# A change to a kernel

A Trainium2 kernel in raw Bass. Each change is traced through the code before it is run; then its result is given, and at the end why.

## The inputs

From the reference program:

~~~python
D_MODEL = 1024
BATCH = 1
SEQ = 512
DEPTH = 2
CHUNK = 64
Q_BLOCK = 128
N_MIXERS = 2
N_CONV_LAYERS = (DEPTH + 1) // 2
N_ATTN_LAYERS = DEPTH // 2
CONV_WIDTH = 31
N_HEADS = 8
HEAD_DIM = D_MODEL // N_HEADS // 2
V_DIM = 2 * HEAD_DIM
N_GROUPS = 4
EXPERTS_PER_GROUP = 8
N_EXPERTS = N_GROUPS * EXPERTS_PER_GROUP
TOP_K = 2
D_EXPERT = D_MODEL // 2
ROW_BLOCK = 256
EPS = 1e-6
kernel_name = "hybrid_conv_diffattn_hmoe"
_drawn_inputs = setup_inputs
def setup_inputs(seed: int = 0) -> dict:
    key = jax.random.key(seed)
    ks = iter(jax.random.split(key, 32))
    f32 = jnp.float32
    def nrm(shape, scale):
        return jax.random.normal(next(ks), shape, f32) * scale
    def gain(shape):
        return 1.0 + nrm(shape, 0.02)
    D, NC, NA = D_MODEL, N_CONV_LAYERS, N_ATTN_LAYERS
    return {
        "x": nrm((BATCH, SEQ, D), 1.0),
        "norm1_g": gain((DEPTH, D)),
        "norm2_g": gain((DEPTH, D)),
        "conv_w_in": nrm((NC, D, 2 * D), D ** -0.5),
        "conv_b_in": nrm((NC, 2 * D), 0.02),
        "conv_dw": nrm((NC, CONV_WIDTH, D), CONV_WIDTH ** -0.5),
        "conv_dw_b": nrm((NC, D), 0.02),
        "conv_ln_g": gain((NC, D)),
        "conv_ln_b": nrm((NC, D), 0.02),
        "conv_w_out": nrm((NC, D, D), D ** -0.5),
        "conv_b_out": nrm((NC, D), 0.02),
        "attn_w_qkv": nrm((NA, D, 3 * D), D ** -0.5),
        "attn_q_g": gain((NA, HEAD_DIM)),
        "attn_k_g": gain((NA, HEAD_DIM)),
        "attn_lq1": nrm((NA, HEAD_DIM), 0.1),
        "attn_lk1": nrm((NA, HEAD_DIM), 0.1),
        "attn_lq2": nrm((NA, HEAD_DIM), 0.1),
        "attn_lk2": nrm((NA, HEAD_DIM), 0.1),
        "attn_subln_g": gain((NA, V_DIM)),
        "attn_w_o": nrm((NA, D, D), D ** -0.5),
        "moe_w_grp": nrm((DEPTH, D, N_GROUPS), D ** -0.5),
        "moe_b_grp": nrm((DEPTH, N_GROUPS), 0.01),
        "moe_w_exp": nrm((DEPTH, D, N_EXPERTS), D ** -0.5),
        "moe_b_exp": nrm((DEPTH, N_EXPERTS), 0.01),
        "moe_w1": nrm((DEPTH, N_EXPERTS, D, D_EXPERT), D ** -0.5),
        "moe_w3": nrm((DEPTH, N_EXPERTS, D, D_EXPERT), D ** -0.5),
        "moe_w2": nrm((DEPTH, N_EXPERTS, D_EXPERT, D), D_EXPERT ** -0.5),
    }
def setup_inputs(seed=0):
    import zlib
    import numpy as np
    out = dict(_drawn_inputs(seed))
    spreads = {}
    factors = {'attn_q_g': 4.045,
     'attn_k_g': 3.078,
     'attn_lq1': 5.234,
     'attn_subln_g': 2.832,
     'moe_b_grp': 8.0,
     'moe_b_exp': 3.95}
    for name, (base, spread) in spreads.items():
        noise = np.random.default_rng([zlib.crc32(name.encode()), seed]).standard_normal(out[name].shape)
        drawn = base * np.exp(spread * noise) if base else spread * noise
        out[name] = __import__('jax').numpy.asarray(drawn.astype(out[name].dtype))
    for name, factor in factors.items():
        out[name] = (out[name] * factor).astype(out[name].dtype)
    return out
~~~

## The kernel

This version passes the check below. Parts that the changes do not touch are left out, as marked.

~~~python
import math
from contextlib import ExitStack
import concourse.bass as bass
from concourse import mybir
F32 = mybir.dt.float32
F16 = mybir.dt.float16
BF16 = mybir.dt.bfloat16
I32 = mybir.dt.int32
ALU = mybir.AluOpType
ACT = mybir.ActivationFunctionType
AX = mybir.AxisListType
P = 128
D = 1024
T = 512
NT = T // P
NC = D // P
EPS = 1e-6
TAPS = 31
TAP_BUFS = 3
# ... lines 20 to 23 left out
GROUPS = 4
PER_GROUP = 8
EXPERTS = GROUPS * PER_GROUP
D_EXPERT = 512
ROUTES = GROUPS + EXPERTS
# ... lines 29 to 37 left out
LAYERS = 2
MIX_UNITS = (6, 8)
MOE_UNITS = 3 * EXPERTS
FIRST = (0, MIX_UNITS[0] + MOE_UNITS)
ROUTE_LOADS = 16 * (12 + 6 * LAYERS)
LAMBDA_INIT = 0.8 - 0.6 * math.exp(-0.3 * 1)
def trunk(nc, x, norm1_g, norm2_g, conv_w_in, conv_b_in, conv_dw, conv_dw_b, conv_ln_g, conv_ln_b,
# ... lines 45 to 52 left out
    with ctx:
        x_res = sb("x_res", [P, NT, D])
        hT = sb("hT", [P, NC, T])
# ... lines 56 to 60 left out
        ident = sb("ident", [P, P])
        ones = sb("ones", [P, P])
# ... lines 63 to 70 left out
        eps = sb("eps", [P, 1])
# ... lines 72 to 75 left out
        norm_g = sb("norm_g", [P, 2 * LAYERS, NC])
        w_route = sb("w_route", [P, LAYERS, NC, ROUTES])
        b_route = sb("b_route", [1, LAYERS, ROUTES])
        chan = sb("chan", [P, NC, TAPS + 5])
# ... lines 80 to 84 left out
        gain_sb = sb("gain_sb", [P, LAYERS, NC])
# ... lines 86 to 90 left out
        banks2 = [ctx.enter_context(nc.psum_tensor(f"banks{2 * i}_{2 * i + 1}", [P, 2, 512], F32)) for i in range(4)]
        bank = [banks2[i // 2][:, i % 2, :] for i in range(8)]
        xn_dram = [nc.dram_tensor(f"xn_dram{l}", [2 * T, D // 2], F32, kind="Internal").ap() for l in range(LAYERS)]
        y_dram = [nc.dram_tensor(f"y_dram{l}", [2 * ASSIGN, D // 2], F32, kind="Internal").ap() for l in range(LAYERS)]
        def small_at(a, n=1):
            return small[:, a:a + n]
        ssq, std, rstd = small_at(0, NT), small_at(4, NT), small_at(8, NT)
        consts_ready, params_loaded, x_loaded = sem("consts_ready"), sem("params_loaded"), [sem(f"x_loaded{t}") for t in range(NT)]
        gain_loaded, route_loaded = sem("gain_loaded"), sem("route_loaded")
# ... lines 100 to 103 left out
        ssq_done, std_done, xn_done = sem("ssq_done"), sem("std_done"), sem("xn_done")
        xt_ready, xt_taken = sem("xt_ready"), sem("xt_taken")
        x_done = sem("x_done")
# ... lines 107 to 111 left out
        xn_stored, logits_ready, exp_in, exp_done = sem("xn_stored"), sem("logits_ready"), sem("exp_in"), sem("exp_done")
# ... lines 113 to 123 left out
        main = [{n: sem(f"{n}_main{l}") for n in names} for l in range(LAYERS)]
        over = [{n: sem(f"{n}_over{l}") for n in names} for l in range(LAYERS)]
        xe_loaded = [[sem(f"xe_loaded{l}_{s}") for s in range(2)] for l in range(LAYERS)]
        y_stored = [[sem(f"y_stored{l}_{s}") for s in range(2)] for l in range(LAYERS)]
        over_xe = [sem(f"over_xe{l}") for l in range(LAYERS)]
        over_y = [sem(f"over_y{l}") for l in range(LAYERS)]
        over_w = [sem(f"over_w{l}") for l in range(LAYERS)]
        over_w2 = [sem(f"over_w2{l}") for l in range(LAYERS)]
        at_copied = [sem(f"at_copied{l}") for l in range(LAYERS)]
        at_copied_over = [sem(f"at_copied_over{l}") for l in range(LAYERS)]
# ... lines 134 to 150 left out
        def w_chunks(n):
            return unit(n).rearrange("p (c n) -> p c n", c=NC)
        xn = area1[:].rearrange("p (t f) -> p t f", t=NT)
        sq_ct = area1[:].rearrange("p (c t) -> p c t", c=NC)
        uT = area2[:].rearrange("p (c t) -> p c t", c=NC)
        chan_rows = area3[0:TAPS + 5, 0:D]
        b_out = area3[0:1, 3072:3072 + D]
# ... lines 158 to 174 left out
        lg = r2(0, NT * ROUTES).rearrange("p (t r) -> p t r", t=NT)
# ... lines 176 to 211 left out
        junk = scratch[:, 4608:5632]
        pairs = [(h, b) for h in range(HEADS) for b in range(NT)]
        score = banks2[0]
        qk_bank = [bank[2], bank[3]]
        ss_bank = bank[4][:, 0:4 * NT]
        rs_bank = [bank[4], bank[1]]
        v_bank, aT_bank, o_bank = bank[5], bank[6], bank[7]
# ... lines 219 to 233 left out
        N_PRE = (0, 2)
        N_MOE = (1, 3)
        @block.sync
        def _(sp):
            def load_unit(dst, halves, done):
                for h in range(2):
                    sp.dma_start(dst[h], halves[h]).then_inc(done, 16)
# ... lines 241 to 244 left out
            def mix_unit(n, src):
                load_unit(chunk_halves(unit(n)), src, unit_loaded[n % RING])
            def moe_weights(l, freed, meanwhile):
                n0 = FIRST[l] + MIX_UNITS[l]
# ... lines 249 to 253 left out
                def load_expert_unit(i, s):
                    src = expert_units(i * 2 + s // 3)[s % 3]
                    load_unit(flat_halves(unit(n0 + s)), src, unit_loaded[(n0 + s) % RING])
# ... lines 257 to 266 left out
                def over_tile(j):
                    e = sp.value_load(ctl[0:1, bass.ds(j + 1, 1)], min_val=0, max_val=EXPERTS - 1)
                    for k, w in enumerate(expert_units(e)):
                        load_unit(flat_halves(unit(n0 + MOE_UNITS + k)), w, over_w[l] if k < 2 else over_w2[l])
# ... lines 271 to 280 left out
            for t in range(NT):
                sp.dma_start(x_res[:, t, :], x[0, t * P:(t + 1) * P, :]).then_inc(x_loaded[t], 16)
                if t == 0:
                    sp.dma_start(norm_g[:, 0, :], norm1_g[0].rearrange("(h p j) -> p h j", h=2, j=4)).then_inc(gain_loaded, 16)
            mix_unit(0, cols_dram(w_in, 0))
            mix_unit(1, cols_dram(w_in, D))
# ... lines 287 to 290 left out
            sp.dma_start(b_out, conv_b_out).then_inc(params_loaded, 16)
            mix_unit(2, cols_dram(w_in, 512))
            mix_unit(3, cols_dram(w_in, D + 512))
            for n in range(2):
                mix_unit(4 + n, rows_dram(w_out, n * 512))
            for n, g in ((1, norm2_g[0]), (2, norm1_g[1]), (3, norm2_g[1])):
                sp.dma_start(norm_g[:, n, :], g.rearrange("(h p j) -> p h j", h=2, j=4)).then_inc(route_loaded, 16)
            for s, (lo, vec) in enumerate(((0, attn_q_g), (64, attn_q_g), (0, attn_k_g), (64, attn_k_g))):
                sp.dma_start(qk_g[lo:lo + 64, s // 2:s // 2 + 1], vec[0].rearrange("(p o) -> p o", o=1)).then_inc(route_loaded, 16)
            sp.dma_start(sub_g[:], attn_subln_g[0].rearrange("(p o) -> p o", o=1)).then_inc(route_loaded, 16)
            for s, vec in enumerate((attn_lq1, attn_lk1, attn_lq2, attn_lk2)):
                sp.dma_start(lam_in[:, s, :], vec.to_broadcast([P, HEAD_DIM])).then_inc(route_loaded, 16)
            for l in range(LAYERS):
                for h in range(2):
                    rows = lambda w: w[l].rearrange("(h p j) n -> p h j n", h=2, j=4)[:, h]
                    sp.dma_start(w_route[:, l, 4 * h:4 * h + 4, 0:GROUPS], rows(moe_w_grp)).then_inc(route_loaded, 16)
                    sp.dma_start(w_route[:, l, 4 * h:4 * h + 4, GROUPS:ROUTES], rows(moe_w_exp)).then_inc(route_loaded, 16)
                sp.dma_start(b_route[:, l, 0:GROUPS], moe_b_grp[l:l + 1, :]).then_inc(route_loaded, 16)
                sp.dma_start(b_route[:, l, GROUPS:ROUTES], moe_b_exp[l:l + 1, :]).then_inc(route_loaded, 16)
            n0 = FIRST[1]
            w_qkv, w_o = attn_w_qkv[0], attn_w_o[0]
            qkv_cols = (0, D, 2 * D, 512, D + 512, 2 * D + 512)
            done = main[0]
            def last_qkv():
                for n in range(3, 6):
                    sp.wait_ge(done["up_ready" if n < 5 else "y_ready"], EXPERTS)
                    mix_unit(n0 + n, cols_dram(w_qkv, qkv_cols[n]))
# ... lines 318 to 321 left out
            for n in range(3):
                mix_unit(n0 + n, cols_dram(w_qkv, qkv_cols[n]))
            sp.wait_ge(qk_ready, 8)
            for n in range(2):
                mix_unit(n0 + 6 + n, rows_dram(w_o, n * 512))
            moe_weights(1, [(v_ready, 4), (qk_ready, 15), (qk_ready, 16), (v_ready, 8)] + [(mix_ready, 16)] * 2,
                        lambda: None)
            for t in range(NT):
                sp.wait_ge(x_done, 12 + t + 1)
                sp.dma_start(out[0, t * P:(t + 1) * P, :], x_res[:, t, :]).then_inc(out_stored, 16)
            sp.wait_ge(out_stored, 16 * NT)
        @block.gpsimd
        def _(pool):
            g = nc.gpsimd
            linked = [0]
            def link(ins):
                linked[0] += 1
                ins.then_inc(pool_chain, 1)
                pool.wait_ge(pool_chain, linked[0])
            link(g.memset(ones[:], 1.0))
            link(g.memset(eps[:], EPS))
# ... lines 343 to 358 left out
            link(g.memset(ident[:], 0.0))
            link(g.affine_select(out=ident[:], in_=ident[:], compare_op=ALU.not_equal, fill=1.0, base=0,
# ... lines 361 to 366 left out
            for ct in range(NC):
                for w in range(1, POOL_TAPS):
# ... lines 369 to 372 left out
                    g.tensor_tensor(pacc[ct % 2], pacc[ct % 2], tap[(k - 1) % TAP_BUFS], ALU.add).then_inc(tap_added, 1)
# ... lines 374 to 422 left out
                g.memset(step_count[:, 0:1], 0.0).then_inc(moe_over, 1)
            moe_rows(0)
            moe_rows(1)
        @block.scalar
        def _(act):
            a = nc.scalar
            linked = [0]
            def link(ins):
                linked[0] += 1
# ... lines 432 to 446 stand in the diff
            act.wait_ge(chan_taken, 1)
            def gate(ct):
                act.wait_ge(glu_ready, ct + 1)
                a.activation(sg[ct % 2], bank[2 * (ct % 2) + 1][:], ACT.Sigmoid,
                             bias=chan[:, ct, TAPS + 4:TAPS + 5]).then_inc(gate_done, 1)
            gate(0)
            for ct in range(NC):
                act.wait_ge(u_done, ct + 1)
                if ct >= 2:
                    act.wait_ge(conv_done, ct - 1)
                for w in range(POOL_TAPS):
                    k = ct * (POOL_TAPS - 1) + w - 1
                    dst = pacc[ct % 2] if w == 0 else tap[k % TAP_BUFS]
                    if w >= 1 and k >= TAP_BUFS:
                        act.wait_ge(tap_added, k - TAP_BUFS + 1)
                    a.activation(dst, u_buf[ct % 2][:, w:w + T], ACT.Copy, scale=chan[:, ct, w:w + 1]).then_inc(tap_made, 1)
                    if w == POOL_TAPS // 2 and ct + 1 < NC:
                        gate(ct + 1)
                if ct >= 1:
                    squares(ct - 1)
            squares(NC - 1)
            act.wait_ge(ln_var, 1)
            a.activation(ln_r, ln_t, ACT.Sqrt, bias=eps[:]).then_inc(ln_std, 1)
            for ct in range(NC):
                act.wait_ge(ln_x, ct + 1)
                a.activation(uT[:, ct, :], uT[:, ct, :], ACT.Silu, bias=chan[:, ct, TAPS + 2:TAPS + 3],
# ... lines 473 to 480 stand in the diff
                act.wait_ge(exp_in, 2 * l + 1)
                a.activation(g_exp, g_dif, ACT.Exp).then_inc(exp_done, 1)
                act.wait_ge(exp_in, 2 * l + 2)
                a.activation(v4(4), v4(3), ACT.Exp).then_inc(exp_done, 1)
            def silu_of(sems, s, e1):
                act.wait_ge(sems["up_ready"], e1)
                a.activation(s_sb[s][SLOTS:P, :], bank[2 + s][0:SLOTS, :], ACT.Silu).then_inc(sems["silu_done"], 1)
            def take_y(sems, s, e1):
                act.wait_ge(sems["y_ready"], e1)
                a.activation(y_sb[s], bank[6 + s][:], ACT.Copy).then_inc(sems["y_taken"], 1)
# ... lines 491 to 503 left out
                    with act.Fori(0, n_over) as j:
                        silu_of(over[l], 0, j + 1)
                        take_y(over[l], 0, j + 1)
                for s in range(2):
                    act.wait_ge(y_stored[l][s], 16 * (EXPERTS // 2))
                act.wait_ge(moe_over, l + 1)
                for t in range(NT):
                    act.dma_start(y_in[t], y_dram[l][4 * t * P:4 * (t + 1) * P, :].rearrange("(p r) f -> p (r f)", r=4)
                                  ).then_inc(y_loaded[t], 16)
# ... lines 513 to 519 stand in the diff
                act.wait_ge(qk_ready, 2 * h + c + 1)
                a.activation(qk_sqb[c], qk_bank[c][:], ACT.Square).then_inc(qk_sq, 1)
                if h >= 1:
                    act.wait_ge(qk_done, 2 * h - 1 + c)
                a.activation(qk_g_sb[c], qk_bank[c][:], ACT.Copy, scale=qk_g[:, c:c + 1]).then_inc(qk_scaled, 1)
            def take_v(h):
                act.wait_ge(v_ready, h + 1)
                if h >= 2:
                    act.wait_ge(o_ready, 4 * (h - 1))
                a.activation(vh[h % 2].rearrange("p b f -> p (b f)"), v_bank[:], ACT.Copy).then_inc(v_done, 1)
            def probabilities(i):
# ... lines 531 to 535 left out
                for c in range(2):
                    a.activation(p_sb[i % 3][:, c, 0:W], score[:, c, 0:W], ACT.Exp, bias=mx[:, i, c:c + 1],
                                 accum_out=ps[:, i, c:c + 1]).then_inc(p_done, 1)
            def o_squares(h):
                for b in range(NT):
# ... lines 541 to 544 left out
                    a.activation(o_junk, oh[h % 2][:, b, :], ACT.Square, accum_out=o_ssq[:, i:i + 1]).then_inc(o_sq, 1)
# ... lines 546 to 551 left out
            for h, g, e in attention_steps():
# ... lines 553 to 572 left out
                if e is not None:
                    act.wait_ge(o_sq, NT * (e + 1))
                    cols = slice(NT * e, NT * (e + 1))
                    a.activation(o_std[:, cols], o_ssq[:, cols], ACT.Sqrt, bias=eps[:], scale=1.0 / P).then_inc(on_std, 1)
                if h is not None:
                    act.wait_ge(qk_ss, 2 * (h + 1))
                    a.activation(qk_std, ss_bank, ACT.Sqrt, bias=eps[:], scale=1.0 / HEAD_DIM).then_inc(qk_root, 1)
            route(1)
            act.wait_ge(lists_done, 2)
            experts(1)
        @block.vector
        def _(dve):
            v = nc.vector
            linked = [0]
            def link(ins):
# ... lines 588 to 612 stand in the diff
            v.memset(small_at(20), 0.0).then_inc(chan_taken, 1)
            def gated(ct):
                ub = u_buf[ct % 2]
                dve.wait_ge(gate_done, ct + 1)
                if ct >= 2:
                    dve.wait_ge(tap_made, (ct - 1) * POOL_TAPS)
                v.scalar_tensor_tensor(ub[:, PAD:PAD + T], bank[2 * (ct % 2)][:], chan[:, ct, TAPS + 3:TAPS + 4], sg[ct % 2],
                                       ALU.add, ALU.mult).then_inc(u_done, 1)
            gated(0)
            for ct in range(NC):
                ub = u_buf[ct % 2]
                dve.wait_ge(u_done, ct + 1)
                sums = (uT[:, ct, :], acc2)
                k0 = tap_count[0]
                for k, w in enumerate(range(POOL_TAPS, TAPS)):
# ... lines 628 to 630 left out
                    if k < 2:
                        ins = v.tensor_scalar(acc, ub[:, w:w + T], chan[:, ct, w:w + 1],
                                              chan[:, ct, TAPS:TAPS + 1] if k == 0 else 0.0, ALU.mult, ALU.add)
                    else:
                        ins = v.scalar_tensor_tensor(acc, ub[:, w:w + T], chan[:, ct, w:w + 1], acc, ALU.mult, ALU.add)
                    ins.then_inc(dve_taps, 1)
                tap_count[0] += TAPS - POOL_TAPS
                if ct + 1 < NC:
                    gated(ct + 1)
                dve.wait_ge(dve_taps, tap_count[0])
                link(v.tensor_tensor(uT[:, ct, :], uT[:, ct, :], acc2, ALU.add))
                dve.wait_ge(tap_added, (ct + 1) * (POOL_TAPS - 1))
                v.tensor_tensor(uT[:, ct, :], uT[:, ct, :], pacc[ct % 2], ALU.add).then_inc(conv_done, 1)
            dve.wait_ge(stats_ready, 1)
            link(v.tensor_scalar(ln_mu, bank[4][:], 1.0 / D, None, ALU.mult))
            link(v.tensor_tensor(ln_t, ln_mu, ln_mu, ALU.mult))
            link(v.scalar_tensor_tensor(ln_t, bank[5][:], 1.0 / D, ln_t, ALU.mult, ALU.subtract))
            v.tensor_scalar(ln_t, ln_t, 0.0, None, ALU.max).then_inc(ln_var, 1)
            dve.wait_ge(ln_std, 1)
            link(v.reciprocal(ln_r, ln_r))
            for ct in range(NC):
                link(v.tensor_tensor(uT[:, ct, :], uT[:, ct, :], ln_mu, ALU.subtract))
                v.tensor_tensor(uT[:, ct, :], uT[:, ct, :], ln_r, ALU.mult).then_inc(ln_x, 1)
            def add_mix(l):
                for t in range(NT):
                    for n in range(2):
# ... lines 657 to 670 stand in the diff
                grp = lg[:, :, 0:GROUPS]
                iota_g = iota_exp[:, 0:GROUPS].unsqueeze(1).to_broadcast([P, NT, GROUPS])
                iota_e = iota_exp[:].unsqueeze(1).to_broadcast([P, NT, EXPERTS])
                link(v.tensor_reduce(v4(0), grp, AX.X, ALU.max))
                link(v.tensor_tensor(g_dif, grp, bt(v4(0), GROUPS), ALU.subtract))
                v.tensor_scalar(g_eq, g_dif, 0.0, None, ALU.is_ge).then_inc(exp_in, 1)
                dve.wait_ge(exp_in, 2 * l + 1)
                link(v.tensor_scalar(g_cand, g_eq, -99.0, 99.0, ALU.mult, ALU.add))
                link(v.tensor_tensor(g_cand, g_cand, iota_g, ALU.add))
                link(v.tensor_reduce(v4(1), g_cand, AX.X, ALU.min))
                link(v.tensor_tensor(g_eq, iota_g, bt(v4(1), GROUPS), ALU.is_equal))
                link(v.tensor_scalar(g_eq, g_eq, BIG, -BIG, ALU.mult, ALU.add))
                for t in range(NT):
                    link(v.tensor_tensor(sel[:, t, :].rearrange("p (g e) -> p g e", g=GROUPS),
                                         lg[:, t, GROUPS:ROUTES].rearrange("p (g e) -> p g e", g=GROUPS),
                                         bt(g_eq[:, t, :], PER_GROUP), ALU.add))
                for k in range(2):
# ... lines 688 to 690 left out
                    link(v.tensor_scalar(tmp, tmp, -99.0, 99.0, ALU.mult, ALU.add))
                    link(v.tensor_tensor(tmp, tmp, iota_e, ALU.add))
                    link(v.tensor_reduce(v8(0)[:, k * NT:(k + 1) * NT], tmp, AX.X, ALU.min))
                    link(v.tensor_tensor(pick[k], iota_e, bt(v8(0)[:, k * NT:(k + 1) * NT], EXPERTS), ALU.is_equal))
                    if k == 0:
                        link(v.tensor_scalar(tmp, pick[0], -BIG, None, ALU.mult))
                        link(v.tensor_tensor(sel, sel, tmp, ALU.add))
                v.tensor_tensor(both, pick[0], pick[1], ALU.add).then_inc(picks_done, 1)
                v.tensor_tensor(v4(3), v4(5), v4(2), ALU.subtract).then_inc(exp_in, 1)
                dve.wait_ge(exp_done, 2 * l + 1)
                link(v.tensor_reduce(v4(6), g_exp, AX.X, ALU.add))
                dve.wait_ge(exp_done, 2 * l + 2)
                link(v.tensor_scalar(v4(7), v4(4), 1.0, None, ALU.add))
                link(v.tensor_tensor(v4(6), v4(6), v4(7), ALU.mult))
                link(v.reciprocal(gates[:, 0, :], v4(6)))
                link(v.tensor_tensor(gates[:, 1, :], gates[:, 0, :], v4(4), ALU.mult))
                dve.wait_ge(ranks_ready, l + 1)
                link(v.tensor_copy(rank, bank[4][:, 0:P].rearrange("p (t e) -> p t e", t=NT)))
                link(v.tensor_copy(count, bank[4][:, P:P + EXPERTS]))
                cmp_e = cmp.rearrange("p (e s) -> p e s", s=STEPS)
                link(v.tensor_tensor(cmp_e, bt(count, STEPS), steps[:].unsqueeze(1).to_broadcast([P, EXPERTS, STEPS]), ALU.is_gt))
                link(v.tensor_reduce(tiles_e, cmp_e, AX.X, ALU.add))
                link(v.tensor_tensor_scan(tiles_inc, ones[:, 0:EXPERTS], tiles_e, 0.0, ALU.mult, ALU.add))
                link(v.tensor_tensor(tiles_base, tiles_inc, tiles_e, ALU.subtract))
                oc = over_cmp[0:1, :].rearrange("p (j e) -> p j e", e=EXPERTS)
                link(v.tensor_tensor(oc, tiles_inc[0:1, :].unsqueeze(1).to_broadcast([1, OVER, EXPERTS]),
                                     iota_tile[0:1, 0:OVER].unsqueeze(2).to_broadcast([1, OVER, EXPERTS]), ALU.is_le))
                link(v.tensor_reduce(over_e[0:1, 1:OVER + 1], oc, AX.X, ALU.add))
                link(v.tensor_copy(over_e[0:1, 0:1], tiles_inc[0:1, EXPERTS - 1:EXPERTS]))
                link(v.tensor_scalar(ctl[:], over_e[0:1, :], float(EXPERTS), None, ALU.min))
                for k in range(2):
                    link(v.tensor_tensor(tmp, rank, pick[k], ALU.mult))
                    link(v.tensor_reduce(v8(1)[:, k * NT:(k + 1) * NT], tmp, AX.X, ALU.add))
                    link(v.tensor_tensor(tmp, pick[k], tiles_base.unsqueeze(1).to_broadcast([P, NT, EXPERTS]), ALU.mult))
                    link(v.tensor_reduce(v8(2)[:, k * NT:(k + 1) * NT], tmp, AX.X, ALU.add))
                cmp_a = cmp[:, 0:2 * NT * STEPS].rearrange("p (a s) -> p a s", s=STEPS)
                link(v.tensor_tensor(cmp_a, bt(v8(1), STEPS), steps[:].unsqueeze(1).to_broadcast([P, 2 * NT, STEPS]), ALU.is_ge))
                link(v.tensor_reduce(v8(3), cmp_a, AX.X, ALU.add))
                link(v.scalar_tensor_tensor(v8(4), v8(3), -float(SLOTS), v8(1), ALU.mult, ALU.add))
                link(v.tensor_scalar(v8(0), v8(0), 99.0, None, ALU.add))
                link(v.scalar_tensor_tensor(v8(5), v8(3), float(EXPERTS - 1), v8(2), ALU.add, ALU.add))
                link(v.tensor_tensor(v8(5), v8(5), v8(0), ALU.subtract))
                link(v.scalar_tensor_tensor(v8(5), v8(3), 0.0, v8(5), ALU.is_gt, ALU.mult))
                link(v.tensor_tensor(v8(5), v8(5), v8(0), ALU.add))
                link(v.tensor_tensor(hot_slot, iota_slot[:].unsqueeze(1).to_broadcast([P, 2 * NT, P]), bt(v8(4), P), ALU.is_equal))
                link(v.tensor_tensor(hot_tile, iota_tile[:].unsqueeze(1).to_broadcast([P, 2 * NT, TILES]), bt(v8(5), TILES), ALU.is_equal))
                v.tensor_tensor(hot_tile, hot_tile, bt(assign1[:].rearrange("p k t -> p (k t)"), TILES), ALU.mult).then_inc(hot_done, 1)
                dve.wait_ge(lists_ready, l + 1)
                link(v.tensor_scalar(list_pad, bank[4][:, 256:256 + TILES], 0.0, FAR, ALU.is_equal, ALU.mult))
                link(v.tensor_scalar(list_f, bank[4][:, 256:256 + TILES], 2.0, half_m2[:], ALU.mult, ALU.add))
                link(v.tensor_tensor(rows_out[:], list_f, list_pad, ALU.add))
# ... lines 742 to 744 left out
            def take_xT(l, sems, s, e1):
                n = N_MOE[l]
                dve.wait_ge(sems["xT_ready"], e1)
                v.tensor_tensor(xeT[s].rearrange("p j h k -> p (j h) k"),
                                bank[s][:].rearrange("p (c k) -> p c k", k=SLOTS),
                                gain_jh[n], ALU.mult).then_inc(sems["xT_taken"], 1)
            def hidden(sems, s, e1):
                dve.wait_ge(sems["silu_done"], e1)
                v.tensor_tensor(h_sb[s], s_sb[s][SLOTS:P, :], bank[2 + s][SLOTS:P, :], ALU.mult).then_inc(sems["h_done"], 1)
                dve.wait_ge(sems["hid_ready"], e1)
                v.tensor_copy(hidT[s].rearrange("p j k -> p (j k)"), bank[4 + s][:, 0:256]).then_inc(sems["hid_taken"], 1)
            gain_jh = {}
            for l in range(LAYERS):
                n = N_MOE[l]
                g8 = gain_sb[:, l, :]
                gain_jh[n] = g8.unsqueeze(2).to_broadcast([P, NC, SLOTS])
            def experts(l):
# ... lines 762 to 765 left out
                            take_xT(l, m, 1 - s, i * 2 + (s + 2))
                        hidden(m, s, i * 2 + (s + 1))
                take_xT(l, m, 0, 1)
                with dve.Fori(0, EXPERTS // 2 - 1) as i:
                    pair(i, False, False)
                pair(EXPERTS // 2 - 1, False, True)
                n_over = dve.value_load(ctl[0:1, 0:1], min_val=0, max_val=OVER)
                with dve.If(n_over > 0):
                    with dve.Fori(0, n_over) as j:
# ... lines 775 to 780 stand in the diff
                                                     x_res[:, t, :], ALU.mult, ALU.add)
                        if k == 0:
                            link(ins)
                        else:
                            ins.then_inc(x_done, 1)
            dve.wait_ge(route_loaded, ROUTE_LOADS)
            for l in range(LAYERS):
                link(v.tensor_copy(gain_sb[:, l, :].rearrange("p (j h) -> p j h", h=2),
                                   norm_g[:, 2 * l + 1, :].rearrange("p (h j) -> p j h", h=2)))
# ... lines 790 to 795 stand in the diff
                link(v.tensor_tensor(lam_in[:, 2 * c, :], lam_in[:, 2 * c, :], lam_in[:, 2 * c + 1, :], ALU.mult))
                ins = v.tensor_reduce(lam_t[:, c:c + 1], lam_in[:, 2 * c, :], AX.X, ALU.add)
                if c == 0:
# ... lines 799 to 805 stand in the diff
            def maxima(i):
                W = P * (pairs[i][1] + 1)
                dve.wait_ge(s_ready, i + 1)
                v.tensor_reduce(mx[:, i, :], score[:, :, 0:W], AX.X, ALU.max, negate=True).then_inc(m_done, 1)
            def combine(i):
                W = P * (pairs[i][1] + 1)
                dve.wait_ge(p_done, 2 * i + 2)
                v.reciprocal(o_r[:, i:i + 1], ps[:, i, 0:1])
                link(v.reciprocal(r1c[:, i:i + 1], ps[:, i, 1:2]))
                link(v.tensor_scalar(r1c[:, i:i + 1], ps[:, i, 0:1], r1c[:, i:i + 1], neg_lam, ALU.mult, ALU.mult))
                if i >= 2:
                    dve.wait_ge(aT_ready, i - 1)
                v.scalar_tensor_tensor(a_sb[i % 2][:, 0:W], p_sb[i % 3][:, 1, 0:W], r1c[:, i:i + 1],
                                       p_sb[i % 3][:, 0, 0:W], ALU.mult, ALU.add).then_inc(a_done, 1)
            def take_o(i):
                h, b = pairs[i]
                dve.wait_ge(o_ready, i + 1)
                v.tensor_scalar(oh[h % 2][:, b, :], o_bank[:, 0:P], o_r[:, i:i + 1], None, ALU.mult).then_inc(o_done, 1)
            def norm_qk(h, c):
                dve.wait_ge(qk_rs_ready, 2 * h + c + 1)
                v.tensor_tensor((qT, kT)[c][h % 2], qk_g_sb[c], rs_bank[c][:], ALU.mult).then_inc(qk_done, 1)
            for h, g, e in attention_steps():
# ... lines 828 to 840 left out
                if h is not None:
                    dve.wait_ge(qk_root, h + 1)
                    link(v.reciprocal(qk_rs, qk_std))
                    for c in range(2):
                        v.tensor_copy(qk_rs_wide[c].rearrange("p (k f) -> p k f", f=HEAD_DIM),
                                      qk_rs[:, 2 * NT * c:2 * NT * (c + 1)].unsqueeze(2).to_broadcast([P, 2 * NT, HEAD_DIM])
                                      ).then_inc(qk_rec, 1)
                if e is not None:
                    dve.wait_ge(on_std, e + 1)
                    cols = slice(NT * e, NT * (e + 1))
                    link(v.reciprocal(o_rn[:, cols], o_std[:, cols]))
                    v.tensor_tensor(oh[e % 2], oh[e % 2], o_rn[:, cols].unsqueeze(2).to_broadcast([P, NT, P]),
                                    ALU.mult).then_inc(on_done, 1)
# ... lines 854 to 856 left out
                    take_o(i + 3)
                if h is not None:
                    norm_qk(h, 1)
                if e is not None:
                    dve.wait_ge(oT_ready, e + 1)
                    v.tensor_scalar(oT[:, e, :], aT_bank[:], sub_g[:], None, ALU.mult).then_inc(oT_done, 1)
            add_mix(1)
            route(1)
            experts(1)
# ... lines 866 to 888 stand in the diff
                last = nc.tensor.transpose(bank[5][:, ct * R:(ct + 1) * R], chan_rows[:, ct * P:(ct + 1) * P], ident[0:R, 0:R])
            last.then_inc(chan_ready, 1)
            def stats(ct):
                pe.wait_ge(sq_done, ct + 1)
                mm(bank[4][:], ones[:], uT[:, ct, :], start=ct == 0, stop=ct == NC - 1)
                return mm(bank[5][:], ones[:], sq_ct[:, ct, :], start=ct == 0, stop=ct == NC - 1)
            pe.wait_ge(xt_taken, 8)
            pe.wait_ge(chan_taken, 1)
            for ct in range(NC):
# ... lines 898 to 903 left out
                project(bank[2 * (ct % 2)][:], w_chunks(ua), hT, cols)
                last = project(bank[2 * (ct % 2) + 1][:], w_chunks(ug), hT, cols)
                last.then_inc(glu_ready, 1)
                if ct >= 3:
                    stats(ct - 3)
            stats(NC - 3)
            stats(NC - 2)
            stats(NC - 1).then_inc(stats_ready, 1)
            def mix_out(l, n0, src, bias):
                for n in range(2):
                    loaded(pe, n0 + n)
# ... lines 915 to 943 stand in the diff
                        mm(bank[4][:, t * EXPERTS:(t + 1) * EXPERTS], ones16[:] if u < t else before16[:], both[:, u, :],
                           start=u == 0, stop=u == t)
                for u in range(NT):
                    last = mm(bank[4][:, P:P + EXPERTS], ones16[:], both[:, u, :], start=u == 0, stop=u == NT - 1)
                last.then_inc(ranks_ready, 1)
                pe.wait_ge(hot_done, l + 1)
                for a in range(2 * NT):
                    last = mm(bank[4][:, 256:256 + TILES], hot_slot[:, a, :], hot_tile[:, a, :], start=a == 0, stop=a == 2 * NT - 1)
                last.then_inc(lists_ready, 1)
            def rows_T(sems, s):
                for j in range(4):
                    last = nc.tensor.transpose(bank[s][:, j * P:(j + 1) * P], xe[s][:, j:j + 509:4], ident[:])
                last.then_inc(sems["xT_ready"], 1)
            def up(sems, s, w1u, w3u, e1):
                pe.wait_ge(sems["xT_taken"], e1)
                w1c, w3c = w_chunks(w1u), w_chunks(w3u)
                for h in range(2):
                    for j in range(4):
                        c = 4 * h + j
                        for q, w in ((0, w1c), (1, w3c)):
                            last = mm(bank[2 + s][q * SLOTS:(q + 1) * SLOTS, :], xeT[s][:, j, h, :], w[:, c, :],
                                      start=c == 0, stop=c == NC - 1)
                return last
            def hid_T(sems, s, e1):
                pe.wait_ge(sems["h_done"], e1)
                alone(pe)
                for j in range(4):
                    last = nc.tensor.transpose(bank[4 + s][:, j * SLOTS:(j + 1) * SLOTS], h_sb[s][:, j:j + 509:4],
                                               ident[0:SLOTS, 0:SLOTS])
                last.then_inc(sems["hid_ready"], 1)
            def down(sems, s, w2u, e1):
                pe.wait_ge(sems["hid_taken"], e1)
                w2c = unit(w2u).rearrange("p (j n) -> p j n", j=4)
                for j in range(4):
                    for q in range(2):
                        last = mm(bank[6 + s][q * SLOTS:(q + 1) * SLOTS, :], hidT[s][:, j, :], w2c[:, j, q * 512:(q + 1) * 512],
                                  start=j == 0, stop=j == 3)
                return last
            def experts(l):
                m = main[l]
                n0 = FIRST[l] + MIX_UNITS[l]
                def pair(i, first, last_pair):
                    for s in range(2):
                        w1u, w3u, w2u = n0 + 3 * s, n0 + 3 * s + 1, n0 + 3 * s + 2
# ... lines 988 to 1006 left out
                n1 = n0 + MOE_UNITS
                with pe.If(n_over > 0):
                    with pe.Fori(0, n_over) as j:
                        o = over[l]
                        pe.wait_ge(over_xe[l], j * 16 + 16)
                        rows_T(o, 0)
                        pe.wait_ge(over_w[l], j * 64 + 64)
                        up(o, 0, n1, n1 + 1, j + 1).then_inc(o["up_ready"], 1)
# ... lines 1015 to 1024 stand in the diff
                u = n0 + 3 * (h // 4) + c
                if half == 0:
                    loaded(pe, u)
                    if h >= 1:
                        pe.wait_ge(qk_scaled, 2 * h - 1 + c)
                for k in range(4 * half, 4 * half + 4):
                    last = mm(qk_bank[c][:], w_chunks(u)[:, k, (h % 4) * P:(h % 4 + 1) * P], hT[:, k, :], start=k == 0, stop=k == NC - 1)
                if half == 1:
                    last.then_inc(qk_ready, 1)
            def sum_squares(h, c):
# ... lines 1035 to 1037 left out
                for t in range(NT):
                    k = 2 * (NT * c + t)
                    last = mm(ss_bank[:, k:k + 2], qk_sqb[c][:, t * P:(t + 1) * P], halves[:, 0:HEAD_DIM + 1:HEAD_DIM],
                              start=True, stop=True)
                last.then_inc(qk_ss, 1)
            def spread_rs(h, c):
# ... lines 1044 to 1046 left out
                for t in range(NT):
                    last = mm(rs_bank[c][:, t * P:(t + 1) * P], qk_rs_wide[c][:, t * P:(t + 1) * P], ident[:], start=True, stop=True)
                last.then_inc(qk_rs_ready, 1)
            def v_half(h, half):
                u = n0 + 3 * (h // 4) + 2
# ... lines 1052 to 1055 left out
                for t in (2 * half, 2 * half + 1):
                    for k in range(NC):
                        last = mm(v_bank[:, t * P:(t + 1) * P], hT[:, k, t * P:(t + 1) * P],
                                  w_chunks(u)[:, k, (h % 4) * P:(h % 4 + 1) * P], start=k == 0, stop=k == NC - 1)
                if half == 1:
                    last.then_inc(v_ready, 1)
            def scores(i):
# ... lines 1063 to 1068 left out
                for c in range(2):
                    lo, hi = c * HEAD_DIM, (c + 1) * HEAD_DIM
                    mm(score[:, c, 0:W], qT[h % 2][lo:hi, b * P:(b + 1) * P], kT[h % 2][lo:hi, 0:W], start=True, stop=False,
                       skip_group_check=True)
                for c in range(2):
                    last = mm(score[:, c, W - CHUNK:W], mask_row[:], mask_col[:], start=False, stop=True,
                              skip_group_check=True)
                last.then_inc(s_ready, 1)
            def transposed(i):
# ... lines 1078 to 1083 left out
                for k in range(b + 1):
                    last = nc.tensor.transpose(aT_bank[:, k * P:(k + 1) * P], a_sb[i % 2][:, k * P:(k + 1) * P], ident[:])
                last.then_inc(aT_ready, 1)
            def weighted(i):
# ... lines 1088 to 1093 left out
                for k in range(b + 1):
                    last = mm(o_bank[:, 0:P], aT[i % 2][:, k * P:(k + 1) * P], vh[h % 2][:, k, :], start=k == 0, stop=k == b)
                last.then_inc(o_ready, 1)
            def output_T(e):
# ... lines 1098 to 1100 left out
                for b in range(NT):
                    last = nc.tensor.transpose(aT_bank[:, b * P:(b + 1) * P], oh[e % 2][:, b, :], ident[:])
# ... lines 1103 to 1142 left out
            mix_out(1, n0 + 6, oT, False)
# ... lines 1144 to 1149 left out
def kernel(**inputs):
# ... lines 1151 to 1159 left out
    args.append(nc.dram_tensor("out_x", (1, T, D), F32, kind="ExternalOutput").ap())
    trunk(nc, *args)
    return run_bass_kernel_spmd(nc, [arrays], core_ids=[0]).results[0]["out_x"]
~~~

## The check

Each version is built for the chip and then run in the instruction-level simulator with its race detector on. The run must end, and the outputs must be finite and agree with the reference within bounds. A version can fail by a data race, a semaphore race, a deadlock, NaN or inf, wrong values, a read of memory that it has not written, or a refusal by the build. The simulator fills memory that was never written with NaN and refuses most reads of bytes that still belong to an earlier tile.

## Change 1, to the kernel above

~~~diff
--- before.py
+++ after.py
@@ -432,15 +432,15 @@
                 ins.then_inc(act_chain, 1)
                 act.wait_ge(act_chain, linked[0])
             act.wait_ge(consts_ready, 1)
-            def norm_stats(n):
-                for t in range(NT):
-                    if n == 0:
-                        act.wait_ge(x_loaded[t], 16)
-                    else:
-                        act.wait_ge(x_done, 4 * (n - 1) + t + 1)
-                    link(a.activation(junk, x_res[:, t, :], ACT.Square, accum_out=ssq[:, t:t + 1]))
-                    a.activation(std[:, t:t + 1], ssq[:, t:t + 1], ACT.Sqrt, bias=eps[:], scale=1.0 / D).then_inc(std_done, 1)
-            norm_stats(N_PRE[0])
+            def norm_stats(n, t):
+                if n == 0:
+                    act.wait_ge(x_loaded[t], 16)
+                else:
+                    act.wait_ge(x_done, 4 * (n - 1) + t + 1)
+                link(a.activation(junk, x_res[:, t, :], ACT.Square, accum_out=ssq[:, t:t + 1]))
+                a.activation(std[:, t:t + 1], ssq[:, t:t + 1], ACT.Sqrt, bias=eps[:], scale=1.0 / D).then_inc(std_done, 1)
+            for t in range(NT):
+                norm_stats(N_PRE[0], t)
             def squares(ct):
                 act.wait_ge(conv_done, ct + 1)
                 a.activation(sq_ct[:, ct, :], uT[:, ct, :], ACT.Square).then_inc(sq_done, 1)
@@ -473,8 +473,8 @@
                              scale=chan[:, ct, TAPS + 1:TAPS + 2]).then_inc(ln_done, 1)
             def route(l):
                 n = N_MOE[l]
-                norm_stats(n)
                 for t in range(NT):
+                    norm_stats(n, t)
                     act.wait_ge(xn_done, 4 * n + t + 1)
                     act.dma_start(xn_dram[l][2 * t * P:2 * (t + 1) * P, :].rearrange("(p h) f -> p h f", h=2),
                                   xn[:, t, :].rearrange("p (h f) -> p h f", h=2)).then_inc(xn_stored, 16)
@@ -513,7 +513,8 @@
             route(0)
             act.wait_ge(lists_done, 1)
             experts(0)
-            norm_stats(N_PRE[1])
+            for t in range(NT):
+                norm_stats(N_PRE[1], t)
             act.wait_ge(lam_sum, 1)
             a.activation(lam_t[:, 2:4], lam_t[:, 0:2], ACT.Exp).then_inc(lam_exp, 1)
             def qk_square(h, c):
@@ -588,25 +589,24 @@
                 linked[0] += 1
                 ins.then_inc(dve_chain, 1)
                 dve.wait_ge(dve_chain, linked[0])
-            def build_hT(n):
-                def take(t):
-                    for h in range(2):
-                        m = 8 * n + 2 * t + h
-                        dve.wait_ge(xt_ready, m + 1)
-                        v.tensor_tensor(hT[:, 4 * h:4 * h + 4, t * P:(t + 1) * P],
-                                        bank[6 + h][:].rearrange("p (j t) -> p j t", j=4),
-                                        norm_g[:, n, 4 * h:4 * h + 4].unsqueeze(2).to_broadcast([P, 4, P]),
-                                        ALU.mult).then_inc(xt_taken, 1)
-                for t in range(NT):
-                    dve.wait_ge(std_done, 4 * n + t + 1)
-                    link(v.reciprocal(rstd[:, t:t + 1], std[:, t:t + 1]))
-                    v.tensor_scalar(xn[:, t, :], x_res[:, t, :], rstd[:, t:t + 1], None, ALU.mult).then_inc(xn_done, 1)
-                    if t >= 1:
-                        take(t - 1)
-                take(NT - 1)
+            def normalise(n, t):
+                dve.wait_ge(std_done, 4 * n + t + 1)
+                link(v.reciprocal(rstd[:, t:t + 1], std[:, t:t + 1]))
+                v.tensor_scalar(xn[:, t, :], x_res[:, t, :], rstd[:, t:t + 1], None, ALU.mult).then_inc(xn_done, 1)
+            def take_hT(n, t):
+                for h in range(2):
+                    dve.wait_ge(xt_ready, 8 * n + 2 * t + h + 1)
+                    v.tensor_tensor(hT[:, 4 * h:4 * h + 4, t * P:(t + 1) * P],
+                                    bank[6 + h][:].rearrange("p (j t) -> p j t", j=4),
+                                    norm_g[:, n, 4 * h:4 * h + 4].unsqueeze(2).to_broadcast([P, 4, P]),
+                                    ALU.mult).then_inc(xt_taken, 1)
             dve.wait_ge(consts_ready, 1)
             dve.wait_ge(gain_loaded, 16)
-            build_hT(N_PRE[0])
+            for t in range(NT):
+                normalise(N_PRE[0], t)
+                if t >= 1:
+                    take_hT(N_PRE[0], t - 1)
+            take_hT(N_PRE[0], NT - 1)
             tap_count = [0]
             dve.wait_ge(chan_ready, 1)
             link(v.tensor_copy(chan[:], bank[5][:, 0:NC * (TAPS + 5)].rearrange("p (c r) -> p c r", c=NC)))
@@ -657,14 +657,16 @@
                         k = 8 * l + 2 * t + n
                         dve.wait_ge(mix_ready, k + 1)
                         xs = x_res[:, t, n * 512:(n + 1) * 512]
-                        ins = v.tensor_tensor(xs, xs, bank[n][:], ALU.add)
+                        ins = v.tensor_tensor(xs, xs, bank[k % 4][:], ALU.add)
                         if n == 0:
                             link(ins)
+                            if t >= 1:
+                                take_hT(N_MOE[l], t - 1)
                         else:
                             ins.then_inc(x_done, 1)
+                    normalise(N_MOE[l], t)
+                take_hT(N_MOE[l], NT - 1)
             def route(l):
-                n = N_MOE[l]
-                build_hT(n)
                 bt = lambda ap, k: ap.unsqueeze(2).to_broadcast([P, ap.shape[1], k])
                 dve.wait_ge(logits_ready, l + 1)
                 link(v.tensor_copy(lg, bank[5][:, 0:NT * ROUTES].rearrange("p (t r) -> p t r", t=NT)))
@@ -775,6 +777,10 @@
                         take_xT(l, over[l], 0, j + 1)
                         hidden(over[l], 0, j + 1)
                 for t in range(NT):
+                    if l + 1 < LAYERS and t >= 2:
+                        normalise(N_PRE[l + 1], t - 2)
+                        if t >= 3:
+                            take_hT(N_PRE[l + 1], t - 3)
                     dve.wait_ge(y_loaded[t], 16 * (l + 1))
                     for k in range(2):
                         ins = v.scalar_tensor_tensor(x_res[:, t, :], y_in[t][:, k * D:(k + 1) * D], gates[:, k, t:t + 1],
@@ -790,6 +796,10 @@
             add_mix(0)
             route(0)
             experts(0)
+            for t in range(NT - 2, NT):
+                normalise(N_PRE[1], t)
+                take_hT(N_PRE[1], t - 1)
+            take_hT(N_PRE[1], NT - 1)
             link(v.tensor_scalar(qk_g[:, 0:1], qk_g[:, 0:1], HEAD_DIM ** -0.5, None, ALU.mult))
             link(v.tensor_scalar(sub_g[:], sub_g[:], 1.0 - LAMBDA_INIT, None, ALU.mult))
             for c in range(2):
@@ -799,7 +809,6 @@
                     link(ins)
                 else:
                     ins.then_inc(lam_sum, 1)
-            build_hT(N_PRE[1])
             dve.wait_ge(lam_exp, 1)
             link(v.tensor_tensor(neg_lam, lam_t[:, 3:4], lam_t[:, 2:3], ALU.subtract))
             link(v.tensor_scalar(neg_lam, neg_lam, -LAMBDA_INIT, None, ALU.add))
@@ -866,23 +875,23 @@
         @block.tensor
         def _(pe):
             mm = nc.tensor.matmul
-            def build_hT(n):
-                for t in range(NT):
-                    pe.wait_ge(xn_done, 4 * n + t + 1)
-                    for h in range(2):
-                        m = 8 * n + 2 * t + h
-                        if m >= 2:
-                            pe.wait_ge(xt_taken, m - 1)
-                        for j in range(4):
-                            last = nc.tensor.transpose(bank[6 + h][:, j * P:(j + 1) * P],
-                                                       xn[:, t, h * 512 + j:h * 512 + j + 509:4], ident[:])
-                        last.then_inc(xt_ready, 1)
+            def transpose_xn(n, t):
+                pe.wait_ge(xn_done, 4 * n + t + 1)
+                for h in range(2):
+                    m = 8 * n + 2 * t + h
+                    if m >= 2:
+                        pe.wait_ge(xt_taken, m - 1)
+                    for j in range(4):
+                        last = nc.tensor.transpose(bank[6 + h][:, j * P:(j + 1) * P],
+                                                   xn[:, t, h * 512 + j:h * 512 + j + 509:4], ident[:])
+                    last.then_inc(xt_ready, 1)
             def project(dst, w, src, cols, start=True, stop=True):
                 for c in range(NC):
                     last = mm(dst, w[:, c, cols], src[:, c, :], start=start and c == 0, stop=stop and c == NC - 1)
                 return last
             pe.wait_ge(consts_ready, 1)
-            build_hT(N_PRE[0])
+            for t in range(NT):
+                transpose_xn(N_PRE[0], t)
             pe.wait_ge(params_loaded, 16 * 6)
             R = TAPS + 5
             for ct in range(NC):
@@ -915,29 +924,34 @@
                 for t in range(NT):
                     for n in range(2):
                         k = 8 * l + 2 * t + n
-                        if t >= 1:
-                            pe.wait_ge(x_done, 8 * l + t)
+                        dst = bank[k % 4]
+                        if t >= 2:
+                            pe.wait_ge(x_done, 8 * l + t - 1)
                         for c in range(NC):
                             if t == 0 and n == 0:
                                 pe.wait_ge((ln_done, oT_done)[l], c + 1)
-                            last = mm(bank[n][:], src[:, c, t * P:(t + 1) * P], w_chunks(n0 + n)[:, c, :],
+                            last = mm(dst[:], src[:, c, t * P:(t + 1) * P], w_chunks(n0 + n)[:, c, :],
                                       start=c == 0, stop=c == NC - 1 and not bias)
                         if bias:
-                            last = mm(bank[n][:], ones[0:1, :], b_out[:, n * 512:(n + 1) * 512], start=False, stop=True)
+                            last = mm(dst[:], ones[0:1, :], b_out[:, n * 512:(n + 1) * 512], start=False, stop=True)
                         last.then_inc(mix_ready, 1)
-            mix_out(0, 4, uT, True)
+                        if t >= 1 and n == 0:
+                            transpose_xn(N_MOE[l], t - 1)
+                        if t >= 1 and n == 1:
+                            logits(l, t - 1)
+                transpose_xn(N_MOE[l], NT - 1)
+                logits(l, NT - 1)
+            def logits(l, t):
+                if l == 0 and t == 0:
+                    pe.wait_ge(route_loaded, ROUTE_LOADS)
+                dst = bank[5][:, t * ROUTES:(t + 1) * ROUTES]
+                pe.wait_ge(xt_taken, 8 * N_MOE[l] + 2 * t + 2)
+                for c in range(NC):
+                    mm(dst, hT[:, c, t * P:(t + 1) * P], w_route[:, l, c, :], start=c == 0, stop=False)
+                last = mm(dst, ones[0:1, :], b_route[:, l, :], start=False, stop=True)
+                if t == NT - 1:
+                    last.then_inc(logits_ready, 1)
             def route(l):
-                n = N_MOE[l]
-                build_hT(n)
-                if l == 0:
-                    pe.wait_ge(route_loaded, ROUTE_LOADS)
-                for t in range(NT):
-                    dst = bank[5][:, t * ROUTES:(t + 1) * ROUTES]
-                    pe.wait_ge(xt_taken, 8 * n + 2 * t + 2)
-                    for c in range(NC):
-                        mm(dst, hT[:, c, t * P:(t + 1) * P], w_route[:, l, c, :], start=c == 0, stop=False)
-                    last = mm(dst, ones[0:1, :], b_route[:, l, :], start=False, stop=True)
-                last.then_inc(logits_ready, 1)
                 pe.wait_ge(picks_done, l + 1)
                 for t in range(NT):
                     for u in range(t + 1):
@@ -1015,10 +1029,12 @@
                         hid_T(o, 0, j + 1)
                         pe.wait_ge(over_w2[l], j * 32 + 32)
                         down(o, 0, n1 + 2, j + 1).then_inc(o["y_ready"], 1)
+            mix_out(0, 4, uT, True)
             route(0)
             pe.wait_ge(lists_done, 1)
             experts(0)
-            build_hT(N_PRE[1])
+            for t in range(NT):
+                transpose_xn(N_PRE[1], t)
             n0 = FIRST[1]
             pe.wait_ge(xt_taken, 8 * (N_PRE[1] + 1))
             def qk_half(h, c, half):
~~~

### Trace

1. Hunks in order.
- ACT: `norm_stats(n, t)` handles one tile. `route` calls it inside the store loop. N_PRE tiles are looped explicitly. Touches junk, ssq, std, `std_done`.
- DVE: `build_hT` splits into `normalise` (rstd, xn, `xn_done`) and `take_hT` (banks 6/7, hT, `xt_taken`).
- DVE `add_mix`: reads `bank[k % 4]`, interleaves both helpers. `route` loses its build.
- DVE `experts`: `normalise(t-2)` and `take_hT(t-3)` sit inside the combine loop, with a tail after `experts(0)`. The later `build_hT` is gone.
- PE: `transpose_xn` handles one tile. `mix_out` writes banks 0..3, waits from t = 2, and interleaves transposes and `logits` (bank 5). The call `mix_out(0, ...)` moves below the definitions.

2. Names. `mix_out` calls `logits`, defined later in the same body. The first call stands after `experts` is defined, so the closure is bound. Between the old and new call sites the printed lines only define functions. DVE `route` loses `n`; its printed lines do not use it, lines 688 to 690 and 742 to 744 are left out, and the enclosing function assigns an `n` anyway.

3. Bank reuse in `mix_out(0)`. k = 0,1 write banks 0,1; k = 2,3 write 2,3; k = 4 (t=2) writes bank 0 after `x_done >= 8*0+2-1 = 1`. `x_done` 1 comes from tile 0's n=1 add, and its n=0 add was linked earlier, so both readers are finished. t=3 waits 2 and reuses banks 2,3. For l=1, t=2 waits 9. Counts before it are 4 from add_mix(0) and 4 from experts(0), so 9 is tile 0 of add_mix(1). At t=0,1 there is no wait: do banks 2,3 have earlier readers? For l=0 they are the GLU banks, read by `gate` and `gated`. `ln_done` follows `ln_var`, which follows every conv and gated step, so they are done. For l=1 they are `qk_bank`, read by the ACT Square and Copy. Those ACT instructions precede the `qk_root` one on ACT's strict FIFO; its consumers lead through `qk_done`, scores, p, a, o to `oT_done >= 8`. Banks 0,1 end through the last probabilities and a, which PE's last transposes in the attention follow. That chain closes it.

4. Deadlock walk, l=0. PE: mix t=0 gives `mix_ready` 1,2; t=1 n=0 gives 3; then `transpose_xn(1,0)` waits `xn_done >= 5`. DVE: adds tile 0, `x_done` 1, `normalise(1,0)` waits `std_done >= 5`. ACT in `route(0)`: `norm_stats(1,0)` waits `x_done >= 1`, runs, std_done 5. DVE raises `xn_done` 5. PE transposes: m=8 waits `xt_taken >= 7`, m=9 waits 8, both met by the first pass's 8 takes. DVE at t=1: adds n=0 on `mix_ready` 3, then `take_hT(1,0)` waits xt_ready 9 and 10, both coming. PE emits mix t=1 n=1 (4), then `logits(0,0)` waits `xt_taken >= 10`, which those two takes give. Middle trip t=2: PE waits x_done 1, emits 5, transposes tile 1 after xn_done 6. That needs x_done 2 from mix_ready 4, already raised. Last: `transpose_xn(1,3)` waits xn_done 8; DVE normalises tile 3, takes it (xt_ready 15,16), and logits waits 16. No cycle. ACT waits xn_done between tiles, which DVE raises without needing the next tile's statistics.

5. Same walk, l=1: std_done starts at 12, xn_done at 12, xt_taken at 24. m=24 waits 23. ACT's `norm_stats(3,0)` waits 9. The pattern repeats.

6. Combine loop, l=0. t=0,1: x_done 5,6. t=2: `normalise(2,0)` waits std_done 9, from ACT after x_done 5. ACT has already issued all y_in DMAs, so it does not stand behind DVE. t=3: normalise(2,1), then `take_hT(2,0)` waits xt_ready 17,18. PE, after `experts(0)`, waits xn_done 9. Tail: normalise 2, take 1, normalise 3, take 2, take 3. Every tile is taken once, in PE's order. For l=1 the guard is false. ACT then waits `lam_sum`, raised after this tail; ACT's four statistics do not need it.

7. Read after write on one engine. `normalise` reads x_res[t] just after an add without a link. The Trainium skill's page on VectorE says its drain does not make a same-engine read-after-write safe. Here std_done depends on ACT's wait on that tile's x_done, so the semaphore orders it. ACT reads x_res[t] while DVE adds tile t+1, which is disjoint.

8. Are gains loaded? `take_hT(1, 0)` reads norm_g[:, 1, :], loaded under `route_loaded`. DVE waits `ROUTE_LOADS` before `add_mix(0)`. PE waits it in `logits` at l=0, t=0, before the first w_route read.

9. Banks 6,7 during `mix_out(1)`: aT_bank's last reader raises oT_done 8, waited at c=7 of the first mix. o_bank was read by `take_o` before the final normalisation that feeds those transposes. After experts(0), bank 6+s is read by ACT `take_y`; ACT's norm_stats follows it in FIFO, and xn_done 9 depends on that. Bank 5 at l=0 held stats, read before `ln_var`; at l=1 it is v_bank, copied before vh was used.

10. `logits` groups in bank 5. Each tile opens its columns with start and closes before the next tile starts. The Trainium skill's PSUM page says a start clears the bits, not data, of the whole bank in the quadrants it writes. Groups are sequential and interleaved work lands in other banks, so finished sums survive. DVE reads only after `logits_ready`, raised at the last tile.

11. hT overwrite. N_MOE tiles overwrite hT after the last projection on PE, since `mix_ready` follows it. N_PRE[1] tiles overwrite it after `logits_ready`, which DVE has waited on. Logits of tile t-1 read columns that the later takes do not touch.

12. xn = area1, now written early. At l=0 the mix reads uT in area2 and b_out in area3; sq_ct in area1 was finished at `stats_ready`. At l=1 the mix still reads oT while xn is written, and the place of oT is left out. In the combine, y_in[2] and y_in[3] are still unread when xn[0] and xn[1] and then hT are written; y_in's place is left out too. If y_in[0] and y_in[1] covered area1, both would be consumed before t=2's normalise, and the lag of two suits that. The printed lines show no overlap.

13. junk in scratch: the old norm_stats used the same x_done thresholds, so its overlap in time with mixing and combining is unchanged. Successive Squares are linked.

14. Forecast: counts, banks and order close on the printed lines. The riskiest new access is bank 0 rewritten at t=2 against DVE's add; `pe.wait_ge(x_done, 8 * l + t - 1)` closes it. The remaining doubt is the hidden placement of oT and y_in against area1 and hT. A pass is expected.

Verdict before the run: it passes the check (chance of passing: 80 in 100).

### Result

The version passed the check.

## Why change 1 passed

A near version deadlocked:

~~~text
DeadlockException: Deadlock detected!
simulate(): machine quiescent with 45 timeline(s) still parked — deadlock:
  core 0 I-112: parked on SemWait { wait: SyncWait { sync_type: semaphore, id: 138, ant_name: Some("mix_ready"), wait_mode: sem_ge_imm, wait_value: Some(8), wait_reg: None }, receive_overhead_ns: 0 }
  core 0 I-1344: parked on SemWait { wait: SyncWait { sync_type: semaphore, id: 123, ant_name: Some("x_done"), wait_mode: sem_ge_imm, wait_value: Some(1), wait_reg: None }, receive_overhead_ns: 8 }
[cut]
~~~

From that version to this one:

~~~diff
--- before.py
+++ after.py
@@ -1030,4 +1030,5 @@
                         pe.wait_ge(over_w2[l], j * 32 + 32)
                         down(o, 0, n1 + 2, j + 1).then_inc(o["y_ready"], 1)
+            mix_out(0, 4, uT, True)
             route(0)
             pe.wait_ge(lists_done, 1)
~~~

The change moves the call `mix_out(0, 4, uT, True)` on the tensor engine from before the router code to just before `route(0)`. It now also issues `transpose_xn` and `logits` for the layer. `logits` and `experts` are defined by then, and the call is the only producer of layer 0's eight `mix_ready` increments.

The near version differs by that one missing line. Its message shows a wait for `mix_ready` at 8 and one for `x_done` at 1. Without the call nothing raises `mix_ready`, so `add_mix(0)` on the vector engine stays at `dve.wait_ge(mix_ready, k + 1)` with k = 0. `x_done` stays 0 and `norm_stats(1, 0)` waits for 1. The tensor engine enters `route(0)` and waits for `picks_done`, which the vector engine never reaches. The owner of the wait for 8 is not printed; likely it is the sync queue reusing the mixer weight slots.

With the call present the order closes. `transpose_xn(1, 0)` comes after three mix groups and needs only tile 0's two adds, and `logits(0, 0)` needs `xt_taken` 10, raised by `take_hT(1, 0)`. Banks rotate over four, and `pe.wait_ge(x_done, 8 * l + t - 1)` guards reuse. The deciding rule comes from the code: every wait needs an increment that is actually issued.

The trace in hindsight. The forecast was right. Steps 2 and 4 decided it: the call's new place and the hand walk of the handshake. Step 12 is false in "y_in[2] and y_in[3] are still unread when xn[0] and xn[1] and then hT are written": the adds reading `y_in[2]` are issued before `normalise` writes xn tile 1, so then only `y_in[3]` is unread. Step 13 is false in "its overlap in time with mixing and combining is unchanged": in `route`, tile t+1's statistics now also follow tile t's `xn_done`, and mixing may run one tile further ahead. Steps 12 and 14 rested on left-out placements of `oT` and `y_in`; the pass settles these for the simulator, not for the chip.

To carry over. When a call is moved below the helpers it newly uses, check that it still stands exactly once before the first wait that depends on its increments, then walk the first tile of the interleaved handshake across every engine.
